# A change to a kernel

A Trainium2 kernel in raw Bass. Each change is traced through the code before it is run; then its result is given, and at the end why.

## The inputs

From the reference program:

~~~python
D_MODEL = 1024
BATCH = 1
SEQ = 512
DEPTH = 1
CTX_LEN = 256
GRID_W = 64
N_MIXERS = 3
ALPHA = (2 * DEPTH) ** 0.25
BETA = (8 * DEPTH) ** -0.25
LN_EPS = 1e-6
RMS_EPS = 1e-6
N_MOD = 6
FFN_HIDDEN = -(-8 * D_MODEL // (3 * 256)) * 256
POOL_WINDOWS = (2, 4, 8, 16)
N_POOL_GROUPS = len(POOL_WINDOWS)
POOL_GROUP_DIM = D_MODEL // N_POOL_GROUPS
HGRN_HEAD_DIM = 128
HGRN_HEADS = D_MODEL // HGRN_HEAD_DIM
HGRN_CHUNK = 64
NA_HEAD_DIM = 64
NA_HEADS = D_MODEL // NA_HEAD_DIM
NA_ROWS = 8
NA_COLS = 16
NA_QBLOCK = 16
NA_KBAND = 32
N_POOL_LAYERS = len(range(0, DEPTH, N_MIXERS))
N_HGRN_LAYERS = len(range(1, DEPTH, N_MIXERS))
N_NA_LAYERS = len(range(2, DEPTH, N_MIXERS))
DEPTH_2 = 2
N_MIXERS_2 = 2
N_MLA_LAYERS = (DEPTH_2 + 1) // N_MIXERS_2
N_HYENA_LAYERS = DEPTH_2 // N_MIXERS_2
MLA_HEADS = 8
QK_NOPE_DIM = 128
QK_ROPE_DIM = 64
V_HEAD_DIM = 128
Q_LORA_RANK = 384
KV_LORA_RANK = 256
MLA_IN_DIM = Q_LORA_RANK + KV_LORA_RANK + QK_ROPE_DIM
ROPE_THETA = 10000.0
def setup_inputs(seed=0):
    out = dict(first_inputs(seed))
    for name, value in second_inputs(seed + 1).items():
        if name != "x":
            out[name + "_2"] = value
    return out
def setup_inputs(seed=0):
    import zlib
    import numpy as np
    out = dict(_drawn_inputs(seed))
    spreads = {}
    factors = {'pool_scale': 8.0,
     'mla_g_q_2': 8.0,
     'mla_g_kv_2': 8.0,
     'hy_freq_2': 3.381,
     'ln2_g_2': 2.762,
     'hy_d_bias_2': 2.853,
     'ln2_b_2': 5.025}
    for name, (base, spread) in spreads.items():
        noise = np.random.default_rng([zlib.crc32(name.encode()), seed]).standard_normal(out[name].shape)
        drawn = base * np.exp(spread * noise) if base else spread * noise
        out[name] = __import__('jax').numpy.asarray(drawn.astype(out[name].dtype))
    for name, factor in factors.items():
        out[name] = (out[name] * factor).astype(out[name].dtype)
    return out
~~~

## The kernel

This version passes the check below. Parts that the changes do not touch are left out, as marked.

~~~python
import math
from contextlib import ExitStack, contextmanager
import numpy as np
import concourse.bass as bass
from concourse import mybir
F32 = mybir.dt.float32
F32R = mybir.dt.float32r
I32 = mybir.dt.int32
ACT = mybir.ActivationFunctionType
ALU = mybir.AluOpType
AX_X = mybir.AxisListType.X
P = 128
T = 512
D = 1024
KD = D // P
# ... lines 16 to 18 left out
HEADS, NOPE, ROPE, VD = 8, 128, 64, 128
RQ, RKV = 384, 256
KQ, KKV = RQ // P, RKV // P
# ... lines 22 to 26 left out
EPS_1, EPS_2, EPS_RMS = 1e-6, 1e-5, 1e-6
HY_EMB, HY_W = 33, 64
SM_SCALE = (NOPE + ROPE) ** -0.5
# ... lines 30 to 49 left out
FIRST_CHUNK = {}
_at = 0
for _name, _n in STREAM:
    FIRST_CHUNK[_name] = _at
    _at += _n
N_CHUNKS = _at
class Val:
    def __init__(self, const, step=0):
        self.const, self.step = const, step
    def __add__(self, n):
        return Val(self.const + n, self.step)
    def __mul__(self, n):
        return Val(self.const * n, self.step * n)
    def half(self):
        assert self.step % 2 == 0
        return Val(self.const // 2, self.step // 2)
    def of(self, loop_index):
        return self.const if not self.step else loop_index * self.step + self.const
class Token:
    def __init__(self, count, val):
        self.count, self.val = count, val
    def before(self):
        assert self.val.step
        return Token(self.count, self.val + -self.val.step)
class Count:
    def __init__(self, handle):
        self.handle, self.val = handle, Val(0)
    def did(self, instruction, by=1):
        instruction.then_inc(self.handle, by)
        self.val = self.val + by
        return Token(self, self.val)
class Program:
# ... lines 82 to 84 left out
        self.raw = [self.count("raw_even"), self.count("raw_odd")]
        self.hi_done, self.lo_done = self.count("hi_done"), self.count("lo_done")
        self.used = self.count("chunk_used")
        self.everything = [self.pe, self.act, self.dve, self.pool, *self.raw, self.hi_done, self.lo_done, self.used]
    def count(self, name):
        return Count(self.ctx.enter_context(self.nc.semaphore("s_" + name)))
    def sb(self, ctx, name, shape, dt=F32):
        return ctx.enter_context(self.nc.sbuf_tensor(name, shape, dt))
    def wait(self, engine, *tokens):
        for t in tokens:
            if t is not None:
                engine.wait_ge(t.count.handle, t.val.of(self.index))
# ... lines 97 to 108 left out
def build_program(nc, a, out):
    ctx = ExitStack()
    with ctx:
        p = Program(nc, ctx)
        PE, SC, VE, GP, SP = nc.tensor, nc.scalar, nc.vector, nc.gpsimd, nc.sync
        pe, act, dve, pool, used = p.pe, p.act, p.dve, p.pool, p.used
        wait = p.wait
        X = p.sb(ctx, "x_residual", [P, KD, T])
        AH = p.sb(ctx, "act_hi", [P, KD, T], F32R)
        AL = p.sb(ctx, "act_lo", [P, KD, T], F32R)
# ... lines 119 to 124 left out
        AFF = p.sb(ctx, "affine", [P, 7, 2, KD])
        ident = p.sb(ctx, "identity", [P, P])
        mean_w = p.sb(ctx, "mean_weights", [P, P])
        ones = p.sb(ctx, "ones", [P, P])
        stat = p.sb(ctx, "stat", [P, 4, 4])
        x_sum = p.sb(ctx, "x_sum", [P, T])
        minus_half = p.sb(ctx, "minus_half", [P, 4])
        ps = ctx.enter_context(nc.psum_tensor("ps", [P, 8, 512], F32))
        def par(name, k=0):
            at, n = PARAMS[name]
            assert k < n
            return PV[:, at + k:at + k + 1]
# ... lines 137 to 139 left out
        def f32(ap):
            return ap.bitcast(F32)
        def tile(buf, k):
            if not isinstance(k, Val) or not k.step:
                return buf[:, k.const if isinstance(k, Val) else k, :]
            return buf[:, bass.ds(k.of(p.index), 1), :].rearrange("p a b -> p (a b)")
        def mm3(o, lh, ll, rh, rl, start, stop, **kw):
            PE.matmul(o, lh, rh, start=start, stop=False, **kw)
            PE.matmul(o, lh, rl, start=False, stop=False, **kw)
            return PE.matmul(o, ll, rh, start=False, stop=stop, **kw)
        stream = a["w_stream"]
        def fetch(c):
            if c.step == 0 and c.const >= N_CHUNKS:
                return
            slot = c.const % 2
            if c.const >= 2:
                wait(SP, Token(p.lo_done, c + -1))
            src = stream[c.const] if not c.step else stream[bass.ds(c.of(p.index), 1)].rearrange("a p n -> (a p) n")
            p.raw[slot].did(SP.dma_start(WR[:, slot, :], src), 16)
        def split(c):
            if c.step == 0 and c.const >= N_CHUNKS:
                return
            slot = c.const % 2
            landed = Token(p.raw[slot], c.half() * 16 + 16)
            if c.const >= 2:
                wait(SC, Token(used, c + -1))
            wait(SC, landed)
            p.hi_done.did(SC.activation(WH[:, slot, :], WR[:, slot, :], ACT.Copy))
            wait(GP, Token(p.hi_done, c + 1))
# ... lines 169 to 173 left out
        def take(c):
            if c.step or c.const + 1 not in early:
                split(c + 1)
            fetch(c + 2)
            wait(PE, Token(p.lo_done, c + 1))
            slot = c.const % 2
            return (WH[:, slot, :].rearrange("p (b m) -> p b m", m=P),
                    WL[:, slot, :].rearrange("p (b m) -> p b m", m=P))
        def take_two(c, tiles):
            blocks, done = [take(c), take(c + 1)], []
            behind = 3
            for k in range(KD + behind):
                for bank, at in ((0, k), (1, k - behind)):
                    if 0 <= at < KD:
                        wh, wl = blocks[bank]
                        if bank == 0:
                            wait(PE, tiles[at])
                        ins = mm3(ps[:, bank, :], wh[:, at, :], wl[:, at, :], AH[:, at, :], AL[:, at, :],
                                  at == 0, at == KD - 1)
                        if at == KD - 1:
                            done.append(used.did(ins))
            return done
# ... lines 196 to 205 left out
        with s1:
            MC = 3
            MW = p.sb(s1, "mod_ring", [P, 4, KD, MC * P])
# ... lines 209 to 239 left out
            wait(VE, cleared, Token(mod_used, Val(4)))
            wait(SC, Token(mod_used, Val(4)))
            wait(SC, got_par)
            got_sc = act.did(SC.activation(sc[:, :], par_all("c"), ACT.Silu))
            def reduce_sin(out_ap, arg, turns, np_):
                t = dve.did(VE.tensor_scalar(turns, arg, INV_2PI, ROUND, ALU.mult, ALU.add))
                wait(VE, t)
                t = dve.did(VE.tensor_scalar(turns, turns, ROUND, None, ALU.subtract))
                for part in (PI2_A, PI2_B, PI2_C):
                    wait(VE, t)
                    t = dve.did(VE.scalar_tensor_tensor(out=arg, in0=turns, scalar=-part, in1=arg,
                                                        op0=ALU.mult, op1=ALU.add))
                wait(VE, t)
                t = dve.did(VE.tensor_scalar(arg, arg, PI_LOW, -PI_LOW, ALU.min, ALU.max))
                if out_ap is None:
                    return t
                wait(SC, t)
                return act.did(SC.activation(out_ap, arg, ACT.Sin))
# ... lines 258 to 276 left out
            wait(GP, th)
            tab_done = pool.did(GP.tensor_tensor(tabl[:, :, :], tabr, f32(tabh[:, :, :]), ALU.subtract))
            def modulate(first, ring):
                for slot in range(2):
                    transfer = first + slot
                    wait(SP, Token(mod_used, transfer + 1))
# ... lines 283 to 285 left out
                for k in range(KD):
                    for slot in range(2):
                        src, dst = MW[:, ring + slot, k, :], macc[:, slot, :]
                        if k == 0:
                            wait(VE, Token(s_mod[ring + slot], s_mod[ring + slot].val),
                                 Token(mod_summed, first + (slot + 1)))
                            ins = VE.tensor_scalar(dst, src, sc[:, 0:1], None, ALU.mult)
                        else:
                            wait(VE, t[slot])
                            ins = VE.scalar_tensor_tensor(out=dst, in0=src, scalar=sc[:, k:k + 1], in1=dst,
# ... lines 296 to 300 left out
            def mod_sum(transfer, slot):
                wait(PE, Token(mod_used, transfer + 5))
# ... lines 303 to 310 left out
            wait(SP, fsd_done)
            for k in range(KD):
                got_x = s_x.did(SP.dma_start(X[:, k, :], a["xT"][k * P:(k + 1) * P, :]), 16)
            with p.loop(2, rises, extra=[s_spec, mod_used, mod_summed, *s_mod]) as order:
# ... lines 315 to 317 left out
                for n in range(2):
                    for kind in range(2):
# ... lines 320 to 327 left out
                        wait(GP, got_before)
# ... lines 329 to 337 left out
                        for q in range(4):
                            engine, count = (GP, pool) if q % 2 == 0 else (VE, dve)
# ... lines 340 to 369 left out
            wait(VE, Token(mod_summed, mod_summed.val))
# ... lines 371 to 388 left out
        def layer_norm(tag, arrived, mean_by_sum, eps, to_a, keep, next_chunk):
            st = ExitStack()
            with st:
                sq = p.sb(st, f"{tag}_squares", [P, 4, T])
                var = p.sb(st, f"{tag}_variance", [P, T])
                val = p.sb(st, f"{tag}_values", [P, KD, T])
# ... lines 395 to 406 left out
                summed = [None] * KD
                for k in range(KD):
                    centred = dve.did(VE.tensor_tensor(X[:, k, :], X[:, k, :], ps[:, 0, :], ALU.subtract))
                    wait(SC, centred, summed[k - 4] if k >= 4 else None)
                    squared = act.did(SC.activation(sq[:, k % 4, :], X[:, k, :], ACT.Square))
                    wait(PE, squared)
                    summed[k] = pe.did(PE.matmul(ps[:, 1, :], mean_w[:, :], sq[:, k % 4, :], start=(k == 0),
                                                 stop=(k == KD - 1)))
                wait(VE, summed[-1])
# ... lines 416 to 422 left out
                wait(GP, t)
# ... lines 424 to 430 left out
                gain, bias = to_a if to_a is not None else keep
                ready, scaled = [], []
                def scale(k, columns, dst):
                    return dve.did(VE.scalar_tensor_tensor(out=dst, in0=X[:, k, :], scalar=columns[:, k:k + 1],
                                                           in1=ps[:, 3, :], op0=ALU.mult, op1=ALU.mult))
                if to_a is None:
                    for k in range(KD):
                        wait(SC, scale(k, gain, val[:, k, :]))
                        ready.append(act.did(SC.activation(X[:, k, :], val[:, k, :], ACT.Identity,
                                                           bias=bias[:, k:k + 1])))
                    return ready
                his = []
                for k in range(KD + 1):
                    if k < KD:
                        scaled.append(scale(k, gain, val[:, k, :]))
                        wait(SC, scaled[k])
                        his.append(act.did(SC.activation(AH[:, k, :], val[:, k, :], ACT.Identity,
                                                         bias=bias[:, k:k + 1])))
# ... lines 449 to 453 left out
                for k in range(KD):
                    if isinstance(keep[0], float):
                        wait(SC, scaled[k])
                        act.did(SC.activation(X[:, k, :], val[:, k, :], ACT.Identity, scale=keep[0],
                                              bias=keep[1][:, k:k + 1]))
                    else:
                        wait(SC, scale(k, keep[0], X[:, k, :]))
                        act.did(SC.activation(X[:, k, :], X[:, k, :], ACT.Identity, bias=keep[1][:, k:k + 1]))
                return ready
        def settle(*engines):
            for engine in engines:
                wait(engine, *(Token(c, c.val) for c in (pe, act, dve, pool)))
# ... lines 466 to 474 left out
        def split_act(dst_hi, dst_lo, src, ready, hi_by=None):
            wait(VE, ready)
            hi = dve.did(VE.tensor_copy(dst_hi, src))
            wait(VE, hi)
            return dve.did(VE.tensor_tensor(dst_lo, src, f32(dst_hi), ALU.subtract))
# ... lines 480 to 485 left out
        def ffn(tag, up, down, conv, a_ready, gate_col):
            st = ExitStack()
            with st:
# ... lines 489 to 495 left out
                def multiply(c, bank, free):
                    wh, wl = take(c)
                    wait(PE, *free)
# ... lines 499 to 502 left out
                def finish_first(j, u, done, free):
                    if conv is None:
                        wait(SC, done, free)
                        return act.did(SC.activation(CG[:, u, :], ps[:, 2 * u, :], ACT.Silu))
                    return conv3(CA[:, u, :], 2 * u, [column(conv, j * 3 + s) for s in range(3)], done, free)
                def finish_second(j, u, first, done):
                    if conv is None:
                        wait(VE, first, done)
# ... lines 511 to 550 left out
                def down_chunk(c, k, first, last_):
                    wh, wl = take(c)
# ... lines 553 to 575 left out
        def out_linear(layer, rh, rl, tiles):
            base = FIRST_CHUNK[layer]
            def one(c, m, s, first):
                wh, wl = take(c)
                out_bank = tile(ps, m)
                for k in range(KD):
                    if first:
                        wait(PE, tiles[k])
                    ins = mm3(out_bank, wh[:, k, :], wl[:, k, :], rh[:, k, :], rl[:, k, :], k == 0, k == KD - 1)
                done = used.did(ins)
                wait(VE, done)
# ... lines 587 to 597 left out
        wait(SP, tab_done)
# ... lines 599 to 602 left out
        with s2:
# ... lines 604 to 609 left out
            for engine in (VE, SC, GP):
                wait(engine, Token(mod_summed, mod_summed.val))
# ... lines 612 to 615 left out
            wait(GP, got_x, got_decay, stage1_dve, clear)
# ... lines 617 to 619 left out
            def window_sum(engine, count, bufs, k, w, t):
                steps = w.bit_length() - 1
                src, lo, hi, width, at = hx[:, k, :], 1, 0, 2, steps % 2
                low_edge, high_edge = 1, L
                while True:
                    dst = bufs[at % 2]
                    wait(engine, t)
                    t = count.did(engine.tensor_tensor(dst[:, low_edge:high_edge],
                                                       src[:, low_edge - lo:high_edge - lo],
                                                       src[:, low_edge + hi:high_edge + hi], ALU.add))
                    if width == w:
                        return dst, t
                    src, lo, hi = dst, width // 2, width // 2
                    low_edge, high_edge = low_edge + lo, high_edge - hi
                    width, at = 2 * width, at + 1
            inputs = {}
            for k in (0, 1, 4, 2, 3, 5, 6, 7):
                t = dve.did(VE.tensor_scalar(hx[:, k, PAD:PAD + T], X[:, k, :], AFF[:, 0, 0, k:k + 1],
                                             MOD[:, k:k + 1], ALU.mult, ALU.add))
                inputs[k] = t
                wait(SC, t)
                scaled[k] = act.did(SC.activation(X[:, k, :], X[:, k, :], ACT.Copy, scale=ALPHA_1))
            def finish_pool(k, total, t, sub_engine, sub_count):
                w = POOL_WINDOWS[k // 2]
                wait(VE, t)
                inside = dve.did(VE.scalar_tensor_tensor(out=df[:, k, :], in0=total[:, PAD:PAD + T], scalar=1.0 / w,
                                                         in1=hx[:, k, PAD:PAD + T], op0=ALU.mult,
                                                         op1=ALU.subtract))
                sides = ((slice(0, PAD), slice(PAD, 2 * PAD)), (slice(T - PAD, T), slice(T, T + PAD)))
                for side, (cols, at) in enumerate(sides):
                    u = dve.did(VE.tensor_tensor(edge[:, 2 * (k // 4) + side, :], total[:, at],
                                                 icnt[:, k // 2, side * PAD:(side + 1) * PAD], ALU.mult))
                for side, (cols, at) in enumerate(sides):
                    wait(VE, u, inside)
                    t = dve.did(VE.tensor_tensor(df[:, k, cols], edge[:, 2 * (k // 4) + side, :], hx[:, k, at],
                                                 ALU.subtract))
                wait(SC, t)
                hi = act.did(SC.activation(AH[:, k, :], df[:, k, :], ACT.Copy))
                wait(sub_engine, hi)
                lows[k] = sub_count.did(sub_engine.tensor_tensor(AL[:, k, :], df[:, k, :], f32(AH[:, k, :]),
                                                                 ALU.subtract))
            narrow = {}
            for k in range(4):
                wait(GP, narrow[k - 1][1] if k else None)
                narrow[k] = window_sum(GP, pool, (scratch_n[:, 0, :], sums_n[:, k, :]), k, POOL_WINDOWS[k // 2],
                                       inputs[k])
            for k in range(4):
                wait(VE, Token(dve, dve.val))
                total, t = window_sum(VE, dve, (scratch_w[:, 0, :], scratch_w[:, 1, :]), 4 + k,
                                      POOL_WINDOWS[2 + k // 2], inputs[4 + k])
                finish_pool(k, *narrow[k], GP, pool)
                finish_pool(4 + k, total, t, VE, dve)
            arrived = []
            for cc in range(2):
                wh, wl = take(Val(cc))
                for g2 in range(2):
                    g = 2 * cc + g2
                    wait(PE, lows[2 * g], lows[2 * g + 1])
                    for m in range(2):
                        for k in range(2):
                            b = (g2 * 2 + m) * 2 + k
                            ins = mm3(ps[:, 2 * g + m, :], wh[:, b, :], wl[:, b, :], AH[:, 2 * g + k, :],
                                      AL[:, 2 * g + k, :], k == 0, k == 1)
                done = used.did(ins)
                wait(VE, done)
                for m in range(4 * cc, 4 * cc + 4):
                    wait(VE, scaled[m])
                    arrived.append(dve.did(VE.scalar_tensor_tensor(out=X[:, m, :], in0=ps[:, m, :],
                                                                   scalar=AFF[:, 0, 1, m:m + 1], in1=X[:, m, :],
                                                                   op0=ALU.mult, op1=ALU.add)))
        ready = layer_norm("n0", arrived, False, EPS_1, (AFF[:, 1, 0, :], AFF[:, 1, 1, :]),
                           (AFF[:, 2, 0, :], AFF[:, 2, 1, :]), FIRST_CHUNK["up_1"])
        for engine in (VE, SC):
            wait(engine, Token(s_spec, s_spec.val))
        arrived = ffn("f0", "up_1", "down_1", None, ready, G2)
        ready = layer_norm("n1", arrived, False, EPS_1, (par_all("ln_g1"), par_all("ln_b1")),
# ... lines 696 to 812 stand in the diff
                            b = i * KQ + k
                            ins = mm3(ps[:, m, :], wh[:, b, :], wl[:, b, :], AH[:, k, :], AL[:, k, :],
                                      k == 0, k == KQ - 1)
# ... lines 816 to 921 stand in the diff
            heads_done = Token(dve, dve.val)
            arrived = out_linear("mla_out", OH, OL, [heads_done] * KD)
        ready = layer_norm("n2", arrived, True, EPS_2, (par_all("a_g0"), par_all("a_b0")),
                           (ALPHA_2, AFF[:, 4, 1, :]), FIRST_CHUNK["up_2"])
        arrived = ffn("f1", "up_2", "down_2", "conv0", ready, None)
        ready = layer_norm("n3", arrived, False, EPS_2, (par_all("f_g0"), par_all("f_b0")),
                           (ALPHA_2, AFF[:, 5, 1, :]), FIRST_CHUNK["hy_in"])
        s5 = ExitStack()
        with s5:
            U = p.sb(s5, "hy_branches", [P, 24, T])
            YH = p.sb(s5, "hy_product_hi", [P, 2, 4, T], F32R)
            YL = p.sb(s5, "hy_product_lo", [P, 2, 4, T], F32R)
            FH = p.sb(s5, "dft_fwd_hi", [P, 16, P], F32R)
            FL = p.sb(s5, "dft_fwd_lo", [P, 16, P], F32R)
            IH = p.sb(s5, "dft_inv_hi", [P, 8, HALF], F32R)
            IL = p.sb(s5, "dft_inv_lo", [P, 8, HALF], F32R)
            KS = p.sb(s5, "hy_filter", [P, 4, T])
            s_tab, s_xs, s_ks = p.count("tables"), p.count("x_spill"), p.count("filter_load")
            spilled = []
            SP_wait = ready
            kept_all = Token(act, act.val)
            wait(SP, kept_all)
            for k in range(KD):
                spilled = s_xs.did(SP.dma_start(a["x_spill"][k], X[:, k, :]), 16)
            base = FIRST_CHUNK["hy_in"]
            settle(VE, SC, SP)
            def short_conv(m, bank, done):
                return conv3(tile(U, m), bank, [column("hy_short", m * 3 + s) for s in range(3)], done, None)
            def branch(c, m, bank, read):
                wh, wl = take(c)
                wait(PE, read)
                for k in range(KD):
                    ins = mm3(ps[:, bank, :], wh[:, k, :], wl[:, k, :], AH[:, k, :], AL[:, k, :],
                              k == 0, k == KD - 1)
                return short_conv(m, bank, used.did(ins))
            b0, b1 = (short_conv(Val(u), u, done) for u, done in enumerate(take_two(Val(base), ready)))
            with p.loop(11, per(2, act=2, dve=4)):
                for u, b in ((0, b0), (1, b1)):
                    branch(Val(base + 2 + u, 2), Val(2 + u, 2), u, Token(dve, Val(b.val.const, 4)))
            branches = Token(dve, dve.val)
            raw_t = X[:, 0:4, :].rearrange("p a b -> p (a b)")
            raw_i = X[:, 4:8, :].rearrange("p a b -> p (a b)")
            wait(SP, spilled)
            s_tab.did(SP.dma_start(raw_t, a["dft_fwd"].rearrange("p a b -> p (a b)")), 16)
            got_tabs = s_tab.did(SP.dma_start(raw_i, a["dft_inv"].rearrange("p a b -> p (a b)")), 16)
            wait(VE, got_tabs)
            flat = lambda t: t[:, :, :].rearrange("p a b -> p (a b)")
            for raw_, h_, l_ in ((raw_t, FH, FL), (raw_i, IH, IL)):
                tabs_done = split_act(flat(h_), flat(l_), raw_, None)
            def conv_half(order, n, z_ready):
                wait(PE, z_ready)
                zsplit = []
                for q in range(4):
                    for m in range(4):
                        zt_ = U[:, 4 * n + m, :].rearrange("p (t two) -> p two t", two=2)
                        src = zt_[:, q // 2, (q % 2) * P:(q % 2 + 1) * P]
                        ins = PE.transpose(ps[:, q, m * P:(m + 1) * P], src, ident[:, :])
                    t = pe.did(ins)
                    wait(SC, t)
                    hi = act.did(SC.activation(AH[:, 4 + q, :], ps[:, q, :], ACT.Copy))
                    wait(VE, hi)
                    zsplit.append(dve.did(VE.tensor_tensor(AL[:, 4 + q, :], ps[:, q, :], f32(AH[:, 4 + q, :]),
                                                           ALU.subtract)))
                wait(PE, zsplit[-1])
                mult_done = zsplit[-1]
                for f in range(2):
                    wait(SP, mult_done, tabs_done, Token(s_spec, Val(s_spec.val.const)))
                    ks = s_ks.did(SP.dma_start(KS[:, :, :], a["spectra"][order, n, f]), 16)
# ... lines 990 to 997 left out
                    S = lambda i: X[:, i, :]
# ... lines 999 to 1006 left out
                    wait(GP, zpm, ks)
                    pool.did(GP.tensor_tensor(S(6), S(2), KS[:, 1, :], ALU.mult))
                    t = pool.did(GP.tensor_tensor(S(7), S(3), KS[:, 3, :], ALU.mult))
                    wait(GP, t)
# ... lines 1011 to 1013 left out
                    wait(GP, t)
# ... lines 1015 to 1025 left out
                    sums = []
# ... lines 1027 to 1029 left out
                    for i, dst in enumerate((1, 3, 5, 7)):
                        wait(SC, sums[i])
                        hi = act.did(SC.activation(YH[:, f, i, :], S(dst), ACT.Copy))
                        wait(VE, hi)
# ... lines 1034 to 1037 left out
                for m in range(4):
                    for parity in range(2):
                        n_k = 0
                        for f in range(2):
                            for kind in range(2):
                                b = (kind * 2 + parity) * 2 + f
                                cols = slice(m * P, (m + 1) * P)
# ... lines 1045 to 1068 left out
            wait(SP, r1[-1])
# ... lines 1070 to 1073 left out
        ready = layer_norm("n4", arrived, True, EPS_2, (par_all("a_g1"), par_all("a_b1")),
                           (ALPHA_2, AFF[:, 6, 1, :]), FIRST_CHUNK["up_3"])
        arrived = ffn("f2", "up_3", "down_3", "conv1", ready, None)
        done = layer_norm("n5", arrived, False, EPS_2, None, (par_all("f_g1"), par_all("f_b1")), None)
        s_out = p.count("stored")
        for k in range(KD):
            wait(SP, done[k])
            stored = s_out.did(SP.dma_start(out[k * P:(k + 1) * P, :], X[:, k, :]), 16)
        wait(SP, stored)
        wait(SP, Token(s_xs, s_xs.val))
def time_order():
    return np.concatenate([np.arange(0, T, 2), np.arange(1, T, 2)])
def shape_constants():
# ... lines 1087 to 1114 left out
    rope = np.stack([np.tile(inv_freq, 4), np.tile(np.repeat([-1.0, 1.0], ROPE // 2), 2)], 1).astype(f32)
    swap = np.zeros((P, P), f32)
    rows = np.arange(P)
# ... lines 1118 to 1129 left out
def weight_stream(i):
# ... lines 1131 to 1140 left out
    for g in range(N_GROUPS):
        hs = slice(4 * g, 4 * g + 4)
        nope = uq[:, :, hs, :NOPE].reshape(KQ, P, 2, 2, P).transpose(2, 1, 3, 0, 4).reshape(2, P, 2 * KQ * P)
        rope = uq[:, :, hs, NOPE:].reshape(KQ, P, 2, P).transpose(2, 1, 0, 3).reshape(2, P, KQ * P)
# ... lines 1145 to 1164 left out
def lay_out(i):
    cols = {
# ... lines 1167 to 1170 left out
        "g_kv": columns(i["mla_g_kv_2"][0]), "hy_short": taps(i["hy_w_short_2"][0]),
# ... lines 1172 to 1205 left out
~~~

## The check

Each version is built for the chip and then run in the instruction-level simulator with its race detector on. The run must end, and the outputs must be finite and agree with the reference within bounds. A version can fail by a data race, a semaphore race, a deadlock, NaN or inf, wrong values, a read of memory that it has not written, or a refusal by the build. The simulator fills memory that was never written with NaN and refuses most reads of bytes that still belong to an earlier tile.

## Change 1, to the kernel above

~~~diff
--- before.py
+++ after.py
@@ -696,117 +696,146 @@
                            (ALPHA_2, AFF[:, 3, 1, :]), FIRST_CHUNK["mla_in"])
         s4 = ExitStack()
         with s4:
-            OH = p.sb(s4, "heads_hi", [P, HEADS, T], F32R)
-            OL = p.sb(s4, "heads_lo", [P, HEADS, T], F32R)
             cosv = p.sb(s4, "rope_cos", [P, T])
             sinv = p.sb(s4, "rope_sin", [P, T])
             swap = p.sb(s4, "rope_swap", [P, P])
             rc = p.sb(s4, "rope_consts", [P, 2])
             krh = p.sb(s4, "k_rope_hi", [P, T], F32R)
             krl = p.sb(s4, "k_rope_lo", [P, T], F32R)
-            W0 = p.sb(s4, "rope_a", [P, T])
-            W1 = p.sb(s4, "rope_b", [P, T])
-            s_rope = p.count("rope")
-            settle(SP, VE, SC)
-            s_rope.did(SP.dma_start(swap[:, :], a["rope_swap"]), 16)
-            s_rope.did(SP.dma_start(rc[:, :], a["rope_consts"]), 16)
-            s4a = ExitStack()
-            with s4a:
-                LAT = p.sb(s4a, "latents", [P, 6, T])
-                posi = p.sb(s4a, "positions", [P, T], I32)
-                turns = p.sb(s4a, "rope_turns", [P, T])
-                sq2 = p.sb(s4a, "rms_squares", [P, 2, T])
-                got_rope = s_rope.did(SP.dma_start(posi[:, :], a["positions"].broadcast_to([P, T])), 16)
-                wait(VE, got_rope)
-                t = dve.did(VE.tensor_copy(W0[:, :], posi[:, :]))
-                wait(VE, t)
-                t = dve.did(VE.tensor_scalar(W0[:, :], W0[:, :], rc[:, 0:1], None, ALU.mult))
-                wait(VE, t)
-                t = reduce_sin(None, W0[:, :], turns[:, :], P)
-                wait(SC, t)
-                sine = act.did(SC.activation(sinv[:, :], W0[:, :], ACT.Sin))
-                wait(VE, t)
-                t = dve.did(VE.scalar_tensor_tensor(out=turns[:, :], in0=W0[:, :], scalar=-1.0, in1=W0[:, :],
-                                                    op0=ALU.mult, op1=ALU.max))
-                wait(VE, t)
-                t = dve.did(VE.tensor_scalar(turns[:, :], turns[:, :], -1.0, math.pi / 2, ALU.mult, ALU.add))
-                wait(SC, t)
-                cosine = act.did(SC.activation(cosv[:, :], turns[:, :], ACT.Sin))
-                wait(VE, sine)
-                signed = dve.did(VE.tensor_scalar(sinv[:, :], sinv[:, :], rc[:, 1:2], None, ALU.mult))
-                base = FIRST_CHUNK["mla_in"]
-                lat, first_two = [], take_two(Val(base), ready)
-                for m in range(6):
-                    if m < 2:
-                        done = first_two[m]
-                    else:
-                        wh, wl = take(Val(base + m))
-                        for k in range(KD):
-                            ins = mm3(ps[:, m, :], wh[:, k, :], wl[:, k, :], AH[:, k, :], AL[:, k, :],
-                                      k == 0, k == KD - 1)
-                        done = used.did(ins)
-                    wait(SC, done)
-                    lat.append(act.did(SC.activation(LAT[:, m, :], ps[:, m, :], ACT.Copy)))
-                sums, free = [], [None, None]
-                for m in range(KQ + KKV):
-                    group, first = (6, m == 0) if m < KQ else (7, m == KQ)
-                    wait(SC, lat[m], free[m % 2])
-                    t = act.did(SC.activation(sq2[:, m % 2, :], LAT[:, m, :], ACT.Square))
-                    wait(PE, t)
-                    for q in range(4):
-                        ins = PE.matmul(ps[:, group, q:q + 1], sq2[:, m % 2, q * P:(q + 1) * P], ones[:, 0:1],
-                                        start=(first and q == 0), stop=(m in (KQ - 1, KQ + KKV - 1)),
-                                        skip_group_check=True)
-                    free[m % 2] = pe.did(ins)
-                a_lows = []
-                for g, (bank, rank, first, n) in enumerate(((6, RQ, 0, KQ), (7, RKV, KQ, KKV))):
-                    wait(VE, free[0], free[1])
-                    t = dve.did(VE.tensor_scalar(stat[:, 2 * g, :], ps[:, bank, 0:4], 1.0 / rank, EPS_RMS,
-                                                 ALU.mult, ALU.add))
-                    wait(GP, t)
-                    t = pool.did(GP.tensor_tensor(stat[:, 2 * g + 1, :], stat[:, 2 * g, :], minus_half[:, :],
-                                                  ALU.pow))
-                    wait(PE, t, lat[g])
-                    for q in range(4):
-                        ins = PE.matmul(ps[:, g, q * P:(q + 1) * P],
-                                        stat[:, 2 * g + 1, q:q + 1].broadcast_to([P, P]),
-                                        ident[:, :], start=True, stop=True, skip_group_check=True)
-                    t = pe.did(ins)
-                    wait(VE, t, lat[5])
-                    for m in range(first, first + n):
-                        gcol = par("g_q", m) if g == 0 else par("g_kv", m - KQ)
-                        t = dve.did(VE.scalar_tensor_tensor(out=LAT[:, m, :], in0=LAT[:, m, :], scalar=gcol,
-                                                            in1=ps[:, g, :], op0=ALU.mult, op1=ALU.mult))
-                        a_lows.append(split_act(AH[:, m, :], AL[:, m, :], LAT[:, m, :], t))
-                def rotate(bank_swap, src, tmp, dst_hi, dst_lo, ready_tok):
-                    wait(PE, ready_tok, got_rope)
-                    t1 = pe.did(PE.matmul(ps[:, bank_swap, :], swap[:, :], src, start=True, stop=True))
-                    wait(VE, t1, signed)
-                    t2 = dve.did(VE.tensor_tensor(tmp, sinv[:, :], ps[:, bank_swap, :], ALU.mult))
-                    wait(VE, t1, cosine)
-                    t3 = dve.did(VE.tensor_tensor(src, src, cosv[:, :], ALU.mult))
-                    wait(VE, t2, t3)
-                    t4 = dve.did(VE.tensor_tensor(src, src, tmp, ALU.add))
-                    return split_act(dst_hi, dst_lo, src, t4)
-                wait(PE, a_lows[-1])
-                k_rope = rotate(2, LAT[:, 5, :], W1[:, :], krh[:, :], krl[:, :], lat[5])
-                lat_done = k_rope
+            W0 = p.sb(s4, "rope_in", [P, 2, T])
+            W1 = p.sb(s4, "rope_swapped", [P, T])
             QH = p.sb(s4, "q_hi", [P, 6, T], F32R)
             QL = p.sb(s4, "q_lo", [P, 6, T], F32R)
             KH = p.sb(s4, "k_hi", [P, 4, T], F32R)
             KL = p.sb(s4, "k_lo", [P, 4, T], F32R)
             VH = p.sb(s4, "v_hi", [P, 4, T], F32R)
             VL = p.sb(s4, "v_lo", [P, 4, T], F32R)
-            PB = p.sb(s4, "probabilities", [P, 2, T])
+            PB = p.sb(s4, "probabilities", [P, 4, T])
             PTH = p.sb(s4, "probs_t_hi", [P, 4, T], F32R)
             PTL = p.sb(s4, "probs_t_lo", [P, 4, T], F32R)
             sm = p.sb(s4, "softmax_stats", [P, 4, 4])
-            settle(VE, SC, PE)
+            with ExitStack() as s4a:
+                LAT = p.sb(s4a, "latents", [P, 6, T])
+                posi = p.sb(s4a, "positions", [P, T], I32)[:, :]
+                turns = p.sb(s4a, "rope_turns", [P, T])[:, :]
+                sq2 = p.sb(s4a, "rms_squares", [P, 2, T])
+            OH = p.sb(s4, "heads_hi", [P, HEADS, T], F32R)
+            OL = p.sb(s4, "heads_lo", [P, HEADS, T], F32R)
+            s_rope = p.count("rope")
+            settle(SP, VE, SC)
+            s_rope.did(SP.dma_start(swap[:, :], a["rope_swap"]), 16)
+            s_rope.did(SP.dma_start(rc[:, :], a["rope_consts"]), 16)
+            got_rope = s_rope.did(SP.dma_start(posi, a["positions"].broadcast_to([P, T])), 16)
+            angle = W0[:, 0, :]
+            wait(VE, got_rope)
+            t = dve.did(VE.tensor_copy(angle, posi))
+            wait(VE, t)
+            t = dve.did(VE.tensor_scalar(angle, angle, rc[:, 0:1], None, ALU.mult))
+            wait(VE, t)
+            reduced = reduce_sin(None, angle, turns, P)
+            wait(VE, reduced)
+            t = dve.did(VE.scalar_tensor_tensor(out=turns, in0=angle, scalar=-1.0, in1=angle,
+                                                op0=ALU.mult, op1=ALU.max))
+            wait(VE, t)
+            from_quarter = dve.did(VE.tensor_scalar(turns, turns, -1.0, math.pi / 2, ALU.mult, ALU.add))
+            def split_kept(dst_hi, dst_lo, src, ready_tok):
+                wait(SC, ready_tok)
+                hi = act.did(SC.activation(dst_hi, src, ACT.Copy))
+                wait(VE, hi)
+                return dve.did(VE.tensor_tensor(dst_lo, src, f32(dst_hi), ALU.subtract))
+            base = FIRST_CHUNK["mla_in"]
+            lat, squared, summed = [], [], []
+            def sum_squares(m):
+                group, first = (6, m == 0) if m < KQ else (7, m == KQ)
+                wait(PE, squared[m])
+                for q in range(4):
+                    ins = PE.matmul(ps[:, group, q:q + 1], sq2[:, m % 2, q * P:(q + 1) * P], ones[:, 0:1],
+                                    start=(first and q == 0), stop=(m in (KQ - 1, KQ + KKV - 1)),
+                                    skip_group_check=True)
+                summed.append(pe.did(ins))
+            def inverse_rms(g, rank):
+                wait(VE, summed[-1])
+                t = dve.did(VE.tensor_scalar(stat[:, 2 * g, :], ps[:, 6 + g, 0:4], 1.0 / rank, EPS_RMS,
+                                             ALU.mult, ALU.add))
+                wait(GP, t)
+                return pool.did(GP.tensor_tensor(stat[:, 2 * g + 1, :], stat[:, 2 * g, :], minus_half[:, :], ALU.pow))
+            def normalise(g, tiles, gains, inverse):
+                wait(PE, inverse, lat[4 * g])
+                for q in range(4):
+                    ins = PE.matmul(ps[:, 4 * g, q * P:(q + 1) * P], stat[:, 2 * g + 1, q:q + 1].broadcast_to([P, P]),
+                                    ident[:, :], start=True, stop=True, skip_group_check=True)
+                wait(VE, pe.did(ins))
+                toks = []
+                for i, m in enumerate(tiles):
+                    wait(VE, lat[m])
+                    toks.append(dve.did(VE.scalar_tensor_tensor(out=LAT[:, m, :], in0=LAT[:, m, :],
+                                                                scalar=par(gains, i), in1=ps[:, 4 * g, :],
+                                                                op0=ALU.mult, op1=ALU.mult)))
+                return toks
+            first_two = take_two(Val(base), ready)
+            for m in range(6):
+                if m < 2:
+                    done = first_two[m]
+                else:
+                    wh, wl = take(Val(base + m))
+                    for k in range(KD):
+                        ins = mm3(ps[:, m, :], wh[:, k, :], wl[:, k, :], AH[:, k, :], AL[:, k, :],
+                                  k == 0, k == KD - 1)
+                    done = used.did(ins)
+                wait(SC, done)
+                lat.append(act.did(SC.activation(LAT[:, m, :], ps[:, m, :], ACT.Copy)))
+                if m == 2:
+                    sum_squares(0)
+                    sum_squares(1)
+                if m >= 3:
+                    sum_squares(m - 1)
+                if m < KQ + KKV:
+                    wait(SC, lat[m], summed[m - 2] if m >= 2 else None)
+                    squared.append(act.did(SC.activation(sq2[:, m % 2, :], LAT[:, m, :], ACT.Square)))
+                if m == 3:
+                    wait(SC, reduced)
+                    sine = act.did(SC.activation(sinv[:, :], angle, ACT.Sin))
+                    wait(SC, from_quarter)
+                    cosine = act.did(SC.activation(cosv[:, :], turns, ACT.Sin))
+                    inverse_q = inverse_rms(0, RQ)
+                    wait(VE, sine)
+                    signed = dve.did(VE.tensor_scalar(sinv[:, :], sinv[:, :], rc[:, 1:2], None, ALU.mult))
+                if m == 4:
+                    scaled_q = normalise(0, range(KQ), "g_q", inverse_q)
+            wait(SC, done)
+            inputs = [split_kept(AH[:, m, :], AL[:, m, :], LAT[:, m, :], scaled_q[m]) for m in range(KQ)]
+            inverse_kv = inverse_rms(1, RKV)
+            def swap_halves(bank, src, raw):
+                wait(PE, raw, got_rope)
+                return pe.did(PE.matmul(ps[:, bank, :], swap[:, :], src, start=True, stop=True))
+            def rotate(bank, src, swapped, dst_hi, dst_lo):
+                wait(VE, swapped, signed)
+                t2 = dve.did(VE.tensor_tensor(W1[:, :], sinv[:, :], ps[:, bank, :], ALU.mult))
+                wait(VE, cosine)
+                t3 = dve.did(VE.tensor_tensor(src, src, cosv[:, :], ALU.mult))
+                wait(VE, t2, t3)
+                t4 = dve.did(VE.tensor_tensor(src, src, W1[:, :], ALU.add))
+                return t2, split_act(dst_hi, dst_lo, src, t4)
+            swapped = swap_halves(5, LAT[:, 5, :], lat[5])
+            scaled_kv = normalise(1, range(KQ, KQ + KKV), "g_kv", inverse_kv)
+            inputs += [split_kept(AH[:, m, :], AL[:, m, :], LAT[:, m, :], scaled_kv[m - KQ])
+                       for m in range(KQ, KQ + KKV)]
+            _, k_rope = rotate(5, LAT[:, 5, :], swapped, krh[:, :], krl[:, :])
+            wait(PE, *inputs[:KQ])
             base = FIRST_CHUNK["mla_heads"]
             def head_group(g, base_c):
-                banks_read = {}
+                before_act, before_dve = act.val, dve.val
+                def keep(dst_hi, dst_lo, bank, done):
+                    wait(SC, done)
+                    hi = act.did(SC.activation(dst_hi, ps[:, bank, :], ACT.Copy))
+                    wait(VE, hi)
+                    return dve.did(VE.tensor_tensor(dst_lo, ps[:, bank, :], f32(dst_hi), ALU.subtract))
+                q_kept, raw = [], []
+                wait(PE, Token(act, before_act + -6))
                 for ch in range(4):
                     wh, wl = take(base_c + ch)
+                    if ch == 2:
+                        wait(PE, k_rope)
                     tiles_of = (2 * ch, 2 * ch + 1) if ch < 2 else (2 + ch,)
                     for i, m in enumerate(tiles_of):
                         for k in range(KQ):
@@ -816,106 +845,91 @@
                     done = used.did(ins)
                     for m in tiles_of:
                         if ch < 2:
-                            wait(SC, done)
-                            hi = act.did(SC.activation(QH[:, m, :], ps[:, m, :], ACT.Copy))
-                            wait(VE, hi)
-                            banks_read[m] = dve.did(VE.tensor_tensor(QL[:, m, :], ps[:, m, :], f32(QH[:, m, :]),
-                                                                     ALU.subtract))
+                            q_kept.append(keep(QH[:, m, :], QL[:, m, :], m, done))
                         else:
-                            wait(SC, done, banks_read.get("w0"))
-                            raw = act.did(SC.activation(W0[:, :], ps[:, m, :], ACT.Copy))
-                            banks_read["w0"] = rotate(6, W0[:, :], W1[:, :], QH[:, m, :], QL[:, m, :], raw)
+                            wait(SC, done, Token(dve, before_dve))
+                            raw.append(act.did(SC.activation(W0[:, m - 4, :], ps[:, m, :], ACT.Copy)))
+                wait(PE, Token(dve, before_dve))
+                swapped = swap_halves(6, W0[:, 0, :], raw[0])
+                rope0 = rotate(6, W0[:, 0, :], swapped, QH[:, 4, :], QL[:, 4, :])
                 wh, wl = take(base_c + 4)
-                wait(PE, *[banks_read[m] for m in range(4)])
+                wait(PE, q_kept[-1])
                 for h in range(4):
                     for k in range(KKV):
                         ins = mm3(ps[:, h, :], wh[:, h * KKV + k, :], wl[:, h * KKV + k, :], AH[:, KQ + k, :],
                                   AL[:, KQ + k, :], k == 0, k == KKV - 1)
                 done = used.did(ins)
-                kread = []
-                for h in range(4):
-                    wait(SC, done)
-                    hi = act.did(SC.activation(KH[:, h, :], ps[:, h, :], ACT.Copy))
-                    wait(VE, hi)
-                    kread.append(dve.did(VE.tensor_tensor(KL[:, h, :], ps[:, h, :], f32(KH[:, h, :]), ALU.subtract)))
+                k_kept = [keep(KH[:, h, :], KL[:, h, :], h, done) for h in range(4)]
+                swapped = swap_halves(7, W0[:, 1, :], raw[1])
+                rope1 = rotate(7, W0[:, 1, :], swapped, QH[:, 5, :], QL[:, 5, :])
                 slot = (base_c + 5).const % 2
                 take(base_c + 5)
-                vread = []
-                wait(PE, banks_read["w0"])
                 for q in range(4):
                     bank = 4 + q
+                    wait(PE, (raw[0], raw[1], rope0[0], rope1[0])[q])
                     for k in range(KKV):
                         cols = slice(q * P, (q + 1) * P)
                         ins = mm3(ps[:, bank, :], AH[:, KQ + k, cols], AL[:, KQ + k, cols],
                                   WH[:, slot, k * T:(k + 1) * T], WL[:, slot, k * T:(k + 1) * T],
                                   k == 0, k == KKV - 1)
                 done = used.did(ins)
+                v_kept = [keep(VH[:, q, :], VL[:, q, :], 4 + q, done) for q in range(4)]
+                exps, probs, transposed, result_read = {}, {}, {}, {}
+                def score(h, q):
+                    rows = slice((h % 2) * ROPE, (h % 2) * ROPE + ROPE)
+                    cols = slice(q * P, (q + 1) * P)
+                    wait(PE, exps.get((h - 1, q)))
+                    mm3(ps[:, q, :], QH[:, h, cols], QL[:, h, cols], KH[:, h, :], KL[:, h, :], True, False)
+                    scored = pe.did(mm3(ps[:, q, :], QH[rows, 4 + h // 2, cols], QL[rows, 4 + h // 2, cols],
+                                        krh[rows, :], krl[rows, :], False, True))
+                    wait(VE, scored)
+                    t = dve.did(VE.tensor_reduce(sm[:, q, 0:1], ps[:, q, :], AX_X, ALU.max))
+                    wait(VE, t)
+                    t = dve.did(VE.tensor_scalar(sm[:, q, 1:2], sm[:, q, 0:1], -SM_SCALE, None, ALU.mult))
+                    wait(SC, t, transposed.get((h - 1, q)))
+                    exps[h, q] = act.did(SC.activation(PB[:, q, :], ps[:, q, :], ACT.Exp, bias=sm[:, q, 1:2],
+                                                       scale=SM_SCALE, accum_out=sm[:, q, 2:3]))
+                def divide(h, q):
+                    wait(VE, exps[h, q])
+                    t = dve.did(VE.reciprocal(sm[:, q, 3:4], sm[:, q, 2:3]))
+                    wait(VE, t)
+                    probs[h, q] = dve.did(VE.tensor_scalar(PB[:, q, :], PB[:, q, :], sm[:, q, 3:4], None, ALU.mult))
+                wait(PE, k_kept[-1], rope1[1])
                 for q in range(4):
-                    wait(SC, done)
-                    hi = act.did(SC.activation(VH[:, q, :], ps[:, 4 + q, :], ACT.Copy))
-                    wait(VE, hi)
-                    vread.append(dve.did(VE.tensor_tensor(VL[:, q, :], ps[:, 4 + q, :], f32(VH[:, q, :]),
-                                                          ALU.subtract)))
-                wait(PE, kread[-1], vread[-1])
-                score_read = {}
-                pt_read = {}
-                pv_done = {}
-                o_read = {}
-                p_free = {}
+                    score(0, q)
+                    if q:
+                        divide(0, q - 1)
+                divide(0, 3)
+                kept, results = {}, None
+                wait(PE, v_kept[-1])
                 for h in range(4):
-                    rows = slice((h % 2) * ROPE, (h % 2) * ROPE + ROPE)
-                    scores = []
                     for q in range(4):
-                        cols = slice(q * P, (q + 1) * P)
-                        wait(PE, score_read.get(q))
-                        mm3(ps[:, q, :], QH[:, h, cols], QL[:, h, cols], KH[:, h, :], KL[:, h, :], True, False)
-                        ins = mm3(ps[:, q, :], QH[rows, 4 + h // 2, cols], QL[rows, 4 + h // 2, cols],
-                                  krh[rows, :], krl[rows, :], False, True)
-                        scores.append(pe.did(ins))
-                    pts = []
-                    for q in range(4):
-                        n = 4 * h + q
-                        slot = n % 2
-                        wait(VE, scores[q])
-                        t = dve.did(VE.tensor_reduce(sm[:, q, 0:1], ps[:, q, :], AX_X, ALU.max))
-                        wait(VE, t)
-                        t = dve.did(VE.tensor_scalar(sm[:, q, 1:2], sm[:, q, 0:1], -SM_SCALE, None, ALU.mult))
-                        wait(SC, t, p_free.get(slot))
-                        e = act.did(SC.activation(PB[:, slot, :], ps[:, q, :], ACT.Exp, bias=sm[:, q, 1:2],
-                                                  scale=SM_SCALE, accum_out=sm[:, q, 2:3]))
-                        score_read[q] = e
-                        wait(VE, e)
-                        t = dve.did(VE.reciprocal(sm[:, q, 3:4], sm[:, q, 2:3]))
-                        wait(VE, t)
-                        t = dve.did(VE.tensor_scalar(PB[:, slot, :], PB[:, slot, :], sm[:, q, 3:4], None, ALU.mult))
-                        bank = 4 + slot
-                        wait(PE, t, pt_read.get(bank))
+                        bank = 4 + q % 2
+                        wait(PE, probs[h, q], kept.get(bank))
                         for kt in range(4):
-                            ins = PE.transpose(ps[:, bank, kt * P:(kt + 1) * P], PB[:, slot, kt * P:(kt + 1) * P],
+                            ins = PE.transpose(ps[:, bank, kt * P:(kt + 1) * P], PB[:, q, kt * P:(kt + 1) * P],
                                                ident[:, :])
-                        t = pe.did(ins)
-                        p_free[slot] = t
+                        transposed[h, q] = pe.did(ins)
                         cols = slice(q * P, (q + 1) * P)
                         src = ps[:, bank, :].rearrange("p (k q) -> p k q", k=4)
-                        wait(SC, t, pv_done.get("last"))
+                        wait(SC, transposed[h, q], results)
                         hi = act.did(SC.activation(PTH[:, :, cols], src, ACT.Copy))
                         wait(VE, hi)
-                        pt_read[bank] = dve.did(VE.tensor_tensor(PTL[:, :, cols], src, f32(PTH[:, :, cols]),
-                                                                 ALU.subtract))
+                        kept[bank] = dve.did(VE.tensor_tensor(PTL[:, :, cols], src, f32(PTH[:, :, cols]),
+                                                              ALU.subtract))
+                        if h < 3:
+                            if q:
+                                divide(h + 1, q - 1)
+                            score(h + 1, q)
+                    if h < 3:
+                        divide(h + 1, 3)
                     bank = 6 + h % 2
-                    wait(PE, pt_read[4], pt_read[5], o_read.get(bank))
+                    wait(PE, kept[4], kept[5], result_read.get(bank))
                     for kt in range(4):
                         ins = mm3(ps[:, bank, :], VH[:, kt, h * P:(h + 1) * P], VL[:, kt, h * P:(h + 1) * P],
                                   PTH[:, kt, :], PTL[:, kt, :], kt == 0, kt == 3)
-                    pv_done["last"] = pe.did(ins)
-                    wait(SC, pv_done["last"])
-                    oh, ol = tile(OH, g + h), tile(OL, g + h)
-                    hi = act.did(SC.activation(oh, ps[:, bank, :], ACT.Copy))
-                    wait(VE, hi)
-                    o_read[bank] = dve.did(VE.tensor_tensor(ol, ps[:, bank, :], f32(oh), ALU.subtract))
-                wait(PE, o_read[6], o_read[7])
-                wait(SC, pv_done["last"])
-                wait(VE, pv_done["last"])
+                    results = pe.did(ins)
+                    result_read[bank] = keep(tile(OH, g + h), tile(OL, g + h), bank, results)
             with p.loop(N_GROUPS, per(6, pe=2 + 4 * (4 + 4 + 1), act=4 + 2 + 4 + 4 + 4 * (4 + 4 + 1),
                                       dve=4 + 2 * 5 + 4 + 4 + 4 * (4 * 5 + 1))):
                 head_group(Val(0, 4), Val(base, 6))
~~~

### Trace

1. The hunks, in order.
   - Allocation: OH and OL move below `s4a`. W0 becomes [P,2,T] and PB [P,4,T]. Q/K/V/PT buffers move up. `s4a` (LAT, posi, turns, sq2) closes at once, so OH/OL can take its bytes.
   - Angles: VE prepares `angle` and `turns`; the two Sin calls move to m == 3.
   - Latents: squares, sums (banks 6, 7) and the q RMS scaling (bank 0) are interleaved with the six chunks; the kv RMS scaling (bank 4) and the AH/AL splits follow them. The k rope uses bank 5.
   - `settle(VE, SC, PE)` goes.
   - head_group: a wait on `before_act + -6`, W0 in two slots, swaps in banks 6 and 7, scores one head ahead, and the three waits at the group's end go.

2. Does OH/OL corrupt live LAT data? LAT is 12 KiB, posi 2, turns 2, sq2 4: 20 KiB under 32 KiB. The names LAT and sq2 are used after the stack closes, but each is written under its own name before being read (`lat.append(...LAT[:, m, :]...)`, `squared.append(...sq2...)`, the posi DMA). The first OH write is `keep(tile(OH, g + h)...)`, after PE's `results`. PE first passed `wait(PE, k_rope)`, and k_rope is the last VE use of LAT. sq2's last reader is PE's sum for m = 4, earlier on PE. Ordered.

3. Do the moved buffers need the removed settle? Their writers are SC and VE, both covered by `settle(SP, VE, SC)`; PE writes only PSUM. W0 and W1 likewise. Closed.

4. Space. Old peak in s4 is OH/OL 32 KiB plus the rest; s4a (20) was already smaller than the Q/K/V set. New growth is W0 +2 and PB +4, so 6 KiB.
   - s4 in bytes: cosv, sinv, krh, krl 8192; swap 512; rc 8; W0 4096; W1 2048; QH/QL 24576; KH/KL/VH/VL 32768; PB 8192; PTH/PTL 16384; sm 64; OH/OL 32768. Sum 129608.
   - X, AH, AL add 49152. Weight slots, if 4096 bytes each, are 24576 for WR, WH, WL. Printed constants add about 4112. That is 207448.
   - Against about 208 KiB, about 5.4 KB remains for the unprinted PV, MOD and others in lines 119 to 124. Parameters are single columns, likely 2 KB or so. It appears to fit, though those lines are left out.

5. Square ring. sq2 slots alternate. m = 0, 1 write slots 0, 1; at m = 2 `sum_squares(0)` and `(1)` run, then square 2 waits `summed[0]`. m = 3: sum 2, square 3 waits `summed[1]`. m = 4: sum 3, square 4 waits `summed[2]`. m = 5: sum 4. Every list index exists when read. `inverse_rms(0)` waits `summed[2]` and reads bank 6 while later sums go to bank 7: no shared bank. The start at q == 0 clears the bank's bits, so columns 1 to 3 overwrite, as the Trainium skill's PSUM page describes; m = 1, 2 then add.

6. Can normalise overwrite LAT under a square? For g = 0 the chain is inverse_q, `summed[2]`, squared[0..2]. For g = 1 it is `summed[4]`. Banks: bank 0 was read by lat[0], bank 4 by lat[4]; `wait(PE, inverse, lat[4 * g])` holds both. AH overwrites follow `wait(SC, done)`, with done from m = 5, the last reader of all AH tiles. Closed.

7. Rope tables. SC waits `reduced`, then `from_quarter`. `signed` waits sine, and rotate waits `signed` and `cosine`. The k swap writes bank 5 after lat[5] read it. `angle` is W0 slot 0; its next writer waits `Token(dve, before_dve)`, after signed, after sine. Closed.

8. Loop counts. pe: 2 swaps + 16 scores + 16 transposes + 4 results = 38; the constant is 2 + 4·9 = 38. act: 4 + 2 + 4 + 4 + 16 + 16 + 4 = 50, and the constant is 50. dve: 4 + 10 + 4 + 4 + 32 + 32 + 16 + 4 = 106, and the constant is 18 + 4 + 84 = 106. used: 6. All agree.

9. Is −6 right? SC's tail in a group is exp(3,3), OH of h = 2, four PTH of h = 3, OH of h = 3. Six follow exp(3,3), so the wait lands on it, and banks 0 to 3 are free (the VE max precedes each exp). In group one, five splits follow lat[5], so the wait reaches square 4. Banks 0 to 3 are covered further by `wait(PE, *inputs[:KQ])`, which follows scaled_q and lat[0..3].

10. Other banks at the next group. Banks 4 and 5: PE waited `kept[4], kept[5]` before the last PV; in group one, k_rope. Banks 6 and 7: `wait(PE, Token(dve, before_dve))` covers the OH keeps and the RMS reads. For V: bank 4 waits raw[0], 5 raw[1], 6 rope0's t2, 7 rope1's t2. The K matmuls wait `q_kept[-1]`; that dve count also exceeds the kv inputs' splits, so AH/AL 3 and 4 are ready.

11. Scores one head ahead. score(1,0) waits exps[0,0] for bank 0. Its exp overwrites PB slot 0 after transposed[0,0]. sm column 1 is rewritten after divide(0,0) waited on exps[0,0]. VE order for h = 0, q = 1: PTL, divide(1,0), score(1,1); exps[1,0] depends only on earlier VE work and a finished transpose. PE's next transpose needs probs[0,2], made before the loop. In the middle, h = 2, probs[2,*] come from h = 1. At h = 3 no score follows. No cycle.

12. PTH reuse. SC waits `results` of the prior head. At h = 0 results is None, but `transposed[0,0]` follows the prior group's PV on PE, and matmuls complete in program order by the TensorE page of the Trainium skill. QH, KH and VH rewrites are held the same way by `done`. Removed end waits: out_linear waits the final dve count, which follows divide(3,3), hence exp(3,3), and the last keep. Closed.

13. Forecast: no ordering gap found. The riskiest access is OH over LAT, closed by `wait(PE, k_rope)`; the residual risks are the tight space total and use of handles after their stack closes. A pass is expected.

Verdict before the run: it passes the check (chance of passing: 79 in 100).

### Result

The version passed the check.

## Why change 1 passed

A near version failed with a data race:

~~~text
PsumBankConflict: PSUM bank conflict (core 0): DVE READ(ps) and the earlier PE WRITE(ps) both use PSUM bank 1, partitions 0-31, and nothing orders them: the earlier instruction is PE instruction #2146 and engine DVE is only synchronized with PE instructions through #2128.
Prior Instruction I-3013 :  PE Matmult out=[dt.float32@ps_set+512:[[4096, 128], [1, 512]]] in=[dt.float32r@act_hi_set+1024:[[4096, 128], [1, 512]], dt.float32r@w_lo_set+640:[[2048, 128], [1, 128]]] start_tensor_calc=False stop_tensor_calc=True tile_size=(128, 128) tile_position=(0, 0)  update:S[s_chunk_used]++1
[cut]
~~~

From that version to this one (the hunks that bear on the fault; one other is left out):

~~~diff
--- before.py
+++ after.py
@@ -761,7 +761,7 @@
                 return pool.did(GP.tensor_tensor(stat[:, 2 * g + 1, :], stat[:, 2 * g, :], minus_half[:, :], ALU.pow))
             def normalise(g, tiles, gains, inverse):
-                wait(PE, inverse, lat[g])
+                wait(PE, inverse, lat[4 * g])
                 for q in range(4):
-                    ins = PE.matmul(ps[:, g, q * P:(q + 1) * P], stat[:, 2 * g + 1, q:q + 1].broadcast_to([P, P]),
+                    ins = PE.matmul(ps[:, 4 * g, q * P:(q + 1) * P], stat[:, 2 * g + 1, q:q + 1].broadcast_to([P, P]),
                                     ident[:, :], start=True, stop=True, skip_group_check=True)
                 wait(VE, pe.did(ins))
@@ -770,5 +770,5 @@
                     wait(VE, lat[m])
                     toks.append(dve.did(VE.scalar_tensor_tensor(out=LAT[:, m, :], in0=LAT[:, m, :],
-                                                                scalar=par(gains, i), in1=ps[:, g, :],
+                                                                scalar=par(gains, i), in1=ps[:, 4 * g, :],
                                                                 op0=ALU.mult, op1=ALU.mult)))
                 return toks
@@ -817,9 +817,9 @@
                 t4 = dve.did(VE.tensor_tensor(src, src, W1[:, :], ALU.add))
                 return t2, split_act(dst_hi, dst_lo, src, t4)
-            swapped = swap_halves(2, LAT[:, 5, :], lat[5])
+            swapped = swap_halves(5, LAT[:, 5, :], lat[5])
             scaled_kv = normalise(1, range(KQ, KQ + KKV), "g_kv", inverse_kv)
             inputs += [split_kept(AH[:, m, :], AL[:, m, :], LAT[:, m, :], scaled_kv[m - KQ])
                        for m in range(KQ, KQ + KKV)]
-            _, k_rope = rotate(2, LAT[:, 5, :], swapped, krh[:, :], krl[:, :])
+            _, k_rope = rotate(5, LAT[:, 5, :], swapped, krh[:, :], krl[:, :])
             wait(PE, *inputs[:KQ])
             base = FIRST_CHUNK["mla_heads"]
@@ -835,4 +835,6 @@
                 for ch in range(4):
                     wh, wl = take(base_c + ch)
+                    if ch == 2:
+                        wait(PE, k_rope)
                     tiles_of = (2 * ch, 2 * ch + 1) if ch < 2 else (2 + ch,)
                     for i, m in enumerate(tiles_of):
~~~

It holds because the late normalisation uses banks that the first head group reaches only after VE has finished with them. Before the group PE waits only `*inputs[:KQ]`, the three q splits. `scaled_kv` and the k rotation come later on VE, while chunks 0 and 1 already write banks 0 to 3. `ps[:, 4 * g, ...]` puts the kv scale in bank 4 and the rope swap uses bank 5. Their next writers are chunks 2 and 3, behind `if ch == 2: wait(PE, k_rope)`; `k_rope` ends the rotation, after `scaled_kv` on VE.

The near version used banks 1 and 2 without that wait. Its PE write is decoded from the message: `ps_set+512` is bank 1, `act_hi_set+1024` is AH tile 2, `w_lo_set+640` is block 5, so i = 1, k = 2, the last matmul of chunk 0. That chunk has 2·3·3 = 18 matmuls, and 2128 + 18 = 2146, so #2128 fits the last broadcast of `normalise(1, ...)`. The DVE read is therefore very likely `in1=ps[:, g, :]` with g = 1. Bank 2 was likely exposed to chunk 1 as well (not run).

The deciding rule, in the message and the PSUM skill page: two engines on one bank and quadrant need an order.

On a chip. No chip run of this version is shown, and a pass in the simulator leaves that open.

The trace in hindsight. The forecast was right. Step 10 decided it: for banks 4 and 5 it names `k_rope` in group one, and step 9 closes banks 0 to 3 with `wait(PE, *inputs[:KQ])`. Recounted: 129608 and 207448 bytes, 38, 50 and 106 increments, the −6 landing on exp(3,3), and square 4 in group one. Step 4 rested on left-out lines for slot size and remaining space; the message's stride of 2048 elements for two slots of `w_lo_set` bears out 4096 bytes, and the pass settles the fit and the use of handles after their stack closes. Step 13 named OH over LAT as riskiest; the near run broke at the kv-scale bank instead, which here is guarded by the same `wait(PE, k_rope)`.

To carry over. When a change replaces a full settle with narrow waits, list for every PSUM bank the last VE or SC read before the next phase, and check that PE's first write there is ordered after that read, for example by a wait on that read, on a later compute instruction of the same engine, or on a compute instruction of another engine that had itself waited for the read.
